# A change to a kernel

A Trainium2 kernel in raw Bass. Each change is traced through the code before it is run; then its result is given, and at the end why.

## The inputs

From the reference program:

~~~python
D_MODEL = 2048
BATCH = 1
SEQ = 256
DEPTH = 1
CHUNK = 64
Q_BLOCK = 128
SB_HEADS = 8
SB_HEAD_DIM = 128
D_SB = SB_HEADS * SB_HEAD_DIM
D_CONV = D_MODEL // 2
CONV_WIDTH = 31
D_FF = 4 * D_MODEL
EPS = 1e-6
IN_SPLITS = (D_SB, D_SB, D_SB, D_CONV, D_CONV, D_MODEL, D_MODEL)
D_IN = sum(IN_SPLITS)
MEM_LEN = 256
RMS_EPS = 1e-6
DN_HEAD_DIM = 128
DN_WIDTH = D_MODEL // 2
DN_HEADS = DN_WIDTH // DN_HEAD_DIM
DN_CONV = 4
DN_CHUNK = 64
RW_HEAD_DIM = 64
RW_WIDTH = D_MODEL - DN_WIDTH
RW_HEADS = RW_WIDTH // RW_HEAD_DIM
RW_DECAY_LORA = 64
RW_AAA_LORA = 64
RW_GATE_LORA = 128
RW_GN_EPS = 64e-5
DN_COLS = 4 * DN_WIDTH + 2 * DN_HEADS
RW_COLS = 3 * RW_WIDTH + RW_DECAY_LORA + RW_AAA_LORA + RW_GATE_LORA
IN_COLS = DN_COLS + RW_COLS
XA_HEADS = 4
XA_HEAD_DIM = 128
XA_WIDTH = XA_HEADS * XA_HEAD_DIM
FFN_HIDDEN = 4 * D_MODEL
_drawn_inputs = setup_inputs
def setup_inputs(seed=0):
    out = dict(first_inputs(seed))
    for name, value in second_inputs(seed + 1).items():
        if name != "x":
            out[name + "_2"] = value
    return out
def setup_inputs(seed=0):
    import zlib
    import numpy as np
    out = dict(_drawn_inputs(seed))
    spreads = {}
    factors = {'g_conv_ln': 3.865,
     'b_conv_ln': 4.654,
     'g_post_mix': 3.362,
     'g_pre_mlp': 3.772,
     'g_post_mlp': 4.06,
     'mix_norm_w_2': 4.854,
     'dn_norm_w_2': 64.0,
     'rw_w2_2': 64.0,
     'rw_a0_2': 5.393,
     'rw_a2_2': 5.964,
     'rw_k_k_2': 64.0,
     'rw_k_a_2': 8.0,
     'rw_ln_w_2': 175.908,
     'rw_ln_b_2': 200.0,
     'xa_norm_w_2': 42.911,
     'mem_norm_w_2': 43.053,
     'ffn_norm_w_2': 35.328,
     'final_norm_w_2': 21.082}
    for name, (base, spread) in spreads.items():
        noise = np.random.default_rng([zlib.crc32(name.encode()), seed]).standard_normal(out[name].shape)
        drawn = base * np.exp(spread * noise) if base else spread * noise
        out[name] = jnp.asarray(drawn.astype(out[name].dtype))
    for name, factor in factors.items():
        out[name] = (out[name] * factor).astype(out[name].dtype)
    return out
~~~

## The kernel

This version passes the check below. Parts that the changes do not touch are left out, as marked.

~~~python
from contextlib import ExitStack
import numpy as np
import concourse.bass as bass
from concourse import mybir
F32 = mybir.dt.float32
F32R = mybir.dt.float32r
ALU = mybir.AluOpType
ACT = mybir.ActivationFunctionType
AX = mybir.AxisListType
P = 128
T = 256
D = 2048
DT = D // P
EPS = 1e-6
PAD = 4
COLS = T + PAD
# ... lines 17 to 39 left out
LEVELS = 7
HALF = P // 2
# ... lines 42 to 47 left out
    before = (i[:, None] < i[None, :]).astype(np.float32)
# ... lines 49 to 51 left out
    return np.concatenate([np.eye(P, dtype=np.float32), np.ones((P, P), np.float32), later, before, big, incl, head],
                          axis=1)
# ... lines 54 to 60 left out
    out.append(np.concatenate([np.eye(HALF, dtype=np.float32)] * 2, axis=0))
    return np.stack(out, axis=1)
# ... lines 63 to 65 left out
        self.k0, self.x_from, self.bias, self.tiles, self.norm = k0, x_from, bias, tiles, norm
        self.tokens = kind in ("tokens", "tokens add")
        self.last = self.tokens and k0 == (FF_PIECES - 1) * D
# ... lines 69 to 71 left out
        self.b0, self.s0, self.sum0, self.sq0 = plan.blocks, plan.slabs, plan.sums, plan.squares
# ... lines 73 to 88 left out
class Steps:
    def __init__(self, sem, names):
        self.sem, self.names, self.n = sem, names, 0
    def at(self, name, r=0):
        return r * len(self.names) + self.names.index(name) + 1
    def done(self, ins, name, r=0):
        self.n += 1
        assert self.at(name, r) == self.n, (name, r, self.names[(self.n - 1) % len(self.names)])
        ins.then_inc(self.sem, 1)
    def wait(self, eng, name, r=0):
        eng.wait_ge(self.sem, self.at(name, r))
# ... lines 100 to 103 left out
def build_program(nc, a, out):
    plan = Plan()
    ctx = ExitStack()
    with ctx:
# ... lines 108 to 115 left out
        def sem(name):
            return ctx.enter_context(nc.semaphore(name))
# ... lines 118 to 130 left out
        work = at("work", [P, 64, COLS], F32)
# ... lines 132 to 141 left out
        def v1(name, i=0):
# ... lines 143 to 181 left out
        att_z, att_zs, att_ln, att_sp, att_s, att_t = [sem("att_" + n) for n in ("z", "zs", "ln", "sp", "s", "t")]
# ... lines 183 to 185 left out
        ln_sum, ln_mid, ln_sq, ln_var, ln_std = [sem("ln_" + n) for n in ("sum", "mid", "sq", "var", "std")]
# ... lines 187 to 195 left out
        def dve_link(ins):
            seq["dve"] += 1
            ins.then_inc(dve_seq, 1)
            nc.vector.wait_ge(dve_seq, seq["dve"])
# ... lines 200 to 203 left out
        def run_blocks(eng, n, unroll, body, after=None, each=None):
# ... lines 205 to 260 left out
        def take_half(act, g, i, v):
# ... lines 262 to 269 left out
            else:
                for t in range(2):
                    c = g.bias + 2 * (i * g.unroll + v) + t
                    ins = nc.scalar.activation(half[:, t], pg[:, par, t, T:2 * T], ACT.Identity,
                                               bias=vec[:, bass.ds(c, 1)])
                ins.then_inc(half_out, 1)
        def gemm_act(act, g, after=None, follows=None, each=None, left=0, after_first=False):
# ... lines 277 to 364 left out
        def gemm_dve(dve, g, after=None, follows=None, each=None, left=0, ahead=None):
# ... lines 366 to 377 left out
        def tokens_slab(pe, g, par, j, slot, s):
            first, last = j == 0, j == g.groups - 1
# ... lines 380 to 395 left out
        def gemm_pe(pe, g, after=None, x_tiles=None, of=None, each=None, begun=0):
# ... lines 397 to 451 left out
        def first_act(act, j):
            act.wait_ge(resid_in[j], 16)
            for k in range(4 * j, 4 * j + 4):
                nc.scalar.activation(xb[:, k, 0:T], resid[:, k], ACT.Copy, scale=v1("g_pre_mix", k)).then_inc(first_hi, 1)
# ... lines 456 to 475 left out
        def norm_root(act, n):
# ... lines 477 to 481 left out
            nc.scalar.activation(rs[:, :], rs[:, :], ACT.Exp, scale=-0.5).then_inc(norm_rs, 1)
# ... lines 483 to 500 left out
        def mem_act(act, k):
# ... lines 502 to 504 left out
            nc.scalar.activation(xb[:, k, 0:T], work[:, MEM + k, PAD:COLS], ACT.Copy,
                                 scale=v2("mem_norm_w_2", k)).then_inc(mem_hi, 1)
# ... lines 507 to 511 left out
        def mem_root_act(act):
# ... lines 513 to 515 left out
            nc.scalar.activation(rs_mem, rs_mem, ACT.Exp, scale=-0.5).then_inc(mem_rs, 1)
# ... lines 517 to 558 left out
        def token_std_act(act, g, n):
# ... lines 560 to 564 left out
            nc.scalar.activation(token_std, token_tot, ACT.Sqrt, scale=1.0 / D, bias=EPS).then_inc(token_sd, 1)
# ... lines 566 to 623 left out
        def gained_act(act, n, m, gain, k):
            nc.scalar.activation(xa[:, k, 0:T], resid[:, k], ACT.Copy, scale=gain(k)).then_inc(norm_hi, 1)
# ... lines 626 to 689 left out
        def y_weight_act(act, k, weight):
            y = work[:, YS + k, PAD:COLS]
            nc.scalar.activation(y, y, ACT.Copy, scale=weight(k)).then_inc(y_weighted, 1)
# ... lines 693 to 711 left out
        def y_scale_dve(dve, e, q, n):
            norm_rs_dve(dve, n)
            dve.wait_ge(y_weighted, DT * e + 4 * q + 4)
            root = rs
            nc.vector.tensor_tensor(y4(q), y4(q), root[:, None, :].to_broadcast([P, 4, T]), ALU.mult).then_inc(y_ready, 1)
# ... lines 717 to 727 left out
        def next_act(act, e, n, q, weight):
            if not e:
                wait_added(act, e, q)
            for k in range(4 * q, 4 * q + 4):
                if e:
                    act.wait_ge(acc_tile, k + 1)
                nc.scalar.activation(xa[:, k, 0:T], resid[:, k], ACT.Copy, scale=weight(k)).then_inc(norm_hi, 1)
# ... lines 735 to 810 left out
        def att_act(act, m):
# ... lines 812 to 817 left out
            if m % 2 == 0:
# ... lines 819 to 825 left out
                act_link(nc.scalar.activation(la[:, :], la[:, :], ACT.Exp, scale=-1.0))
                nc.scalar.activation(la[:, :], la[:, :], ACT.Ln, bias=1.0).then_inc(att_ln, 1)
            else:
                act.wait_ge(att_t, h + 1)
                nc.scalar.activation(la[:, :], zs[:, :], ACT.Exp).then_inc(att_a, 1)
        def att_dve(dve, m):
# ... lines 832 to 838 left out
            if m % 2 == 0:
# ... lines 840 to 844 left out
                dve_link(nc.vector.scalar_tensor_tensor(out=la[:, :], in0=zs[:, :], scalar=0.0, in1=la[:, :],
                                                        op0=ALU.max, op1=ALU.add))
                nc.vector.tensor_tensor(diag(la), diag(la), both("before"), ALU.mult).then_inc(att_sp, 1)
            else:
                dve.wait_ge(att_s, h + 1)
                dve_link(nc.vector.tensor_tensor(zs[:, :], zs[:, :], ps[1][:, 0:3 * P], ALU.subtract))
# ... lines 851 to 869 left out
        def ln_act(act, m):
# ... lines 871 to 873 left out
            if m == 2:
                act.wait_ge(ln_var, 1)
                act_link(nc.scalar.activation(rs[:, :], ps[1][:, 0:T], ACT.Ln, scale=1.0 / CV, bias=EPS))
                nc.scalar.activation(rs[:, :], rs[:, :], ACT.Exp, scale=-0.5).then_inc(ln_std, 1)
            if m in (3, 4):
                act.wait_ge(ln_y, 1)
                for c in range(4 * (m - 3), 4 * (m - 2)):
                    ins = nc.scalar.activation(work[:, 16 + c, PAD:COLS], work[:, TY + c, PAD:COLS], ACT.Sigmoid,
                                               scale=v1("g_conv_ln", c), bias=v1("b_conv_ln", c))
# ... lines 883 to 890 left out
        def ln_dve(dve, m):
# ... lines 892 to 895 left out
            if m == 3:
                dve.wait_ge(ln_y, 1)
                for c in range(8):
                    ins = nc.vector.tensor_scalar(work[:, TK + c, PAD:COLS], work[:, TY + c, PAD:COLS],
                                                  v1("g_conv_ln", c), v1("b_conv_ln", c), ALU.mult, ALU.add)
# ... lines 901 to 910 left out
        def pair(x, m, a0=0, a1=T):
            return x[:, 2 * m:2 * m + 2, a0:a1]
        def gate_act(act, t0, m, done):
            nc.scalar.activation(pair(gates(t0), m), pair(gates(t0), m), ACT.Sigmoid).then_inc(done, 1)
        def merge_act(act, m):
            if m >= 0:
                act.wait_ge(merged, m + 1)
                nc.scalar.activation(pair(xa, m), pair(gates(TGS), m), ACT.Copy).then_inc(merged_hi, 1)
        def merge_dve(dve, m):
            if m >= 1:
                dve.wait_ge(merged_hi, m)
                nc.vector.tensor_tensor(pair(xa, m - 1, T, 2 * T), pair(gates(TGS), m - 1),
                                        pair(xa, m - 1).bitcast(F32), ALU.subtract).then_inc(x_ready, 2)
            if m < 8:
                dve.wait_ge(evacuated, g_cvo.b0 + m + 3)
                nc.vector.tensor_tensor(pair(gates(TGS), m), pair(gates(TGS), m), pair(gates(TGC), m),
# ... lines 927 to 935 left out
        DQ, DK, DV, DZ, RR, RK, RV, RL, RG, GA, GB = 0, 8, 16, 24, 32, 40, 48, 56, 57, 58, 59
        g_dn = Gemm(plan, "dn", w2in, D, 0, 1024, xa, "normed", (work, DQ, PAD), norm=4)
        g_gab = Gemm(plan, "gab", w2in, D, 4096, BW, xa, "normed", (work, GA, PAD), tiles=1, norm=4)
        g_vz = Gemm(plan, "dn vz", w2in, D, 1024, 3072, xa, "normed", (work, DK, PAD), norm=4)
# ... lines 940 to 954 left out
        masks = over("masks", [P, LEVELS, HALF], "work", 60 * COLS * 4)
        dnc = over("dnc", [P, 24, T], "xb", 0)
        slot = lambda name, n: over(name, [P, 8, P], "xb", 4096 * n)
        dn_at_, dn_n, dn_e, dn_v = (slot(f"dn_{x}", n) for n, x in ((0, "attn"), (1, "n"), (6, "e"), (7, "v")))
        dn_xx = over("dn_xx", [P, 2, 2, 4, HALF], "xb", 4096 * 2)
        dn_xt = slot("dn_xt", 3)
        dn_nm, dn_tt = (over(f"dn_{x}", [P, 8, HALF], "xb", 4096 * n) for n, x in ((4, "nm"), (5, "tt")))
        dn_eq = over("dn_eq", [P, 4, P], "xb", 4096 * 2)
# ... lines 963 to 996 left out
        rw_xx = [over(f"rw_xx{c}", [P, 2, 2, 4, HALF], "xa", byte) for c, byte in enumerate((8192, 12288, 28672))]
# ... lines 998 to 1004 left out
        rw_g2 = over("rw_g2", [P, 1024], "xa", 20480)
        xs = over("xs", [P, 8, T], "work", 16 * COLS * 4)
# ... lines 1007 to 1015 stand in the diff
        half4 = lambda n: ps[n][:, 0:T].rearrange("p (b c) -> p b c", b=4)
        upper4 = lambda n: ps[2 * n][:, T:2 * T].rearrange("p (b c) -> p b c", b=4)
        update = lambda n: p4[:, 2 * n:2 * n + 2, T:T + P].rearrange("p x (b c) -> p x b c", b=4)
# ... lines 1019 to 1027 left out
        swapped = ((LOW, HIGH), (HIGH, LOW))
        def inverse_pe(pe, S, r, upper, nm, xx, tt):
            last = LEVELS - 1
# ... lines 1031 to 1037 stand in the diff
                        if l == last:
                            ins = nc.tensor.matmul(half4(2 * n)[LOW, m], lhsT=upper[:, 4 * n + m], rhs=xx[LOW, n, 0, m],
                                                   start=True, stop=True)
                            continue
                        for h, o in swapped:
                            if l:
                                ins = nc.tensor.matmul(half4(2 * n)[o, m], lhsT=nm[l % len(nm)][h, 4 * n + m], rhs=xx[h, n, 0, m],
                                                       start=True, stop=True)
                            else:
                                ins = nc.tensor.matmul(half4(2 * n)[h, m], lhsT=nm[0][h, 4 * n + m], rhs=const("ident")[h, h],
                                                       start=True, stop=True)
                    S.pe.done(ins, f"t{l}{s_}", r)
# ... lines 1050 to 1052 left out
                for s_, (n, four) in FOUR.items():
                    S.act.wait(pe, f"t{l}{s_}", r)
                    for m in range(4):
                        if l == last:
                            ins = nc.tensor.matmul(upper4(n)[LOW, m], lhsT=tt[LOW, 4 * n + m], rhs=xx[LOW, n, 1, m],
# ... lines 1058 to 1065 left out
                    S.pe.done(ins, f"u{l}{s_}", r)
                yield
        def inverse_act(act, S, r, xx, tt, xt):
            yield
            for l in range(1, LEVELS):
                h = slice(0, P) if l + 1 < LEVELS else LOW
                for s_, (n, four) in FOUR.items():
                    S.pe.wait(act, f"t{l}{s_}", r)
                    if l > 1:
                        S.pe.wait(act, f"u{l - 1}{s_}", r)
                    S.act.done(nc.scalar.activation(tt[h, four], half4(2 * n)[h], ACT.Copy), f"t{l}{s_}", r)
                if l + 1 == LEVELS:
                    S.dve.wait(act, f"u{l - 1}b", r)
                    for h, o in swapped:
                        ins = nc.scalar.activation(xt[h, :, h].rearrange("p (n m) c -> p n m c", n=2), xx[o, :, 1], ACT.Copy)
                    S.act.done(ins, "xt", r)
                yield
                yield
        mask = lambda l: masks[:, l, None, :].to_broadcast([P, 4, HALF])
        eye = masks[:, LEVELS - 1, None, :].to_broadcast([P, 4, HALF])
        def inverse_m0_dve(S, r, n_, nm):
            for s_, (n, four) in FOUR.items():
                S.dve.done(nc.vector.tensor_tensor(nm[0][:, four], n_[:, four, LOW], mask(0), ALU.mult), f"m0{s_}", r)
        def inverse_x0_dve(dve, S, r, nm, xx):
            S.dve.wait(dve, "m0b", r)
            for h, o in swapped:
                ins = nc.vector.tensor_tensor(xx[o, :, 1], masks[h, LEVELS - 1, None, None, :].to_broadcast([HALF, 2, 4, HALF]),
                                              nm[0][h].rearrange("p (n m) c -> p n m c", n=2), ALU.subtract)
            dve_link(ins)
        def inverse_dve(dve, S, r, n_, nm, xx, xt):
            last = LEVELS - 1
# ... lines 1097 to 1105 stand in the diff
                if not l:
                    continue
                for s_, (n, four) in FOUR.items():
                    S.dve.wait(dve, f"u{l - 1}{s_}", r)
                    S.pe.wait(dve, f"u{l}{s_}", r)
                    if l < last:
                        x = both_alternate(xx, n, l)
                        ins = nc.vector.tensor_tensor(x, x, update(n).rearrange("p x b (q s) -> p x (b q) s", s=1 << l),
                                                      ALU.subtract)
                    else:
# ... lines 1116 to 1121 stand in the diff
                self.pe, self.dve, self.act = (Steps(sem(f"{name}_{e}"), x) for e, x in
                                               (("pe", pe), ("dve", dve), ("act", act)))
        all4 = p4[:, :, :].rearrange("p a (b c) -> p (a b) c", b=2)
        dn_tap, dn_acc, dn_sig, dn_silu = [sem("dn_" + n) for n in ("tap", "acc", "sig", "silu")]
        z_sig, z_done = sem("z_sig"), sem("z_done")
        dn_block = lambda m: g_dn.b0 + m if m < g_dn.blocks else g_vz.b0 + m - g_dn.blocks
        conv_at = lambda m: {10: 22, 11: 18}.get(m, 2 * m)
        def silu_dve(dve, m):
# ... lines 1130 to 1135 stand in the diff
            for j in range(1, 4):
                for c in (2 * m, 2 * m + 1):
                    acc = dnc[:, conv_at(m) + c % 2]
# ... lines 1139 to 1147 left out
        def tap_act(act, m):
            act.wait_ge(evacuated, dn_block(m) + 3)
            if m == 11:
                act.wait_ge(dn_silu, 10)
            for c in (2 * m, 2 * m + 1):
                ins = nc.scalar.activation(dnc[:, conv_at(m) + c % 2], work[:, c, PAD - 3:PAD - 3 + T], ACT.Copy,
                                           scale=v2("dn_conv_w_2", c))
            ins.then_inc(dn_tap, 1)
        def conv_act(act, m):
            act.wait_ge(dn_acc, m + 1)
            pair = slice(2 * m, 2 * m + 2)
            nc.scalar.activation(work[:, pair, PAD:COLS], dnc[:, conv_at(m):conv_at(m) + 2], ACT.Sigmoid).then_inc(dn_sig, 1)
# ... lines 1160 to 1163 left out
                act.wait_ge(z_done, v)
            nc.scalar.activation(shift_d[:, :, :], z_pair(v), ACT.Sigmoid).then_inc(z_sig, 1)
        def z_dve(dve, v):
# ... lines 1167 to 1174 stand in the diff
                z_dve(dve, v - 9)
        def vz_act(act, v):
            if 1 <= v <= 8:
# ... lines 1178 to 1180 left out
            if v < 8:
                tap_act(act, 4 + v)
            if v == 4:
# ... lines 1184 to 1190 stand in the diff
        def l2_square(act, pair):
            act.wait_ge(dn_silu, pair + 5)
            for h in (2 * pair, 2 * pair + 1):
                ins = nc.scalar.activation(l2_sq(h), work[:, DQ + h:DQ + h + 9:8, PAD:COLS], ACT.Square)
            L2.act.done(ins, f"sq{pair % 2}", pair // 2)
        def l2_sum(pe, b):
            L2.act.wait(pe, "sq1", b)
            for n in range(4):
                ins = nc.tensor.matmul(ps[n].rearrange("p (a b) -> p a b", a=2), lhsT=const("ones"), rhs=l2_sq(4 * b + n),
                                       start=True, stop=True)
            L2.pe.done(ins, "sum", b)
# ... lines 1202 to 1219 stand in the diff
            act.wait_ge(masks_in, 32)
            GT.act.done(nc.scalar.activation(gb, ga, ACT.Sigmoid), "beta")
            GT.dve.wait(act, "dt")
            act_link(nc.scalar.activation(s8, ga, ACT.Abs))
            act_link(nc.scalar.activation(s8, s8, ACT.Exp, scale=-1.0))
            GT.act.done(nc.scalar.activation(s8, s8, ACT.Ln, bias=1.0), "ln")
            GT.act.done(nc.scalar.activation(ea[0:2 * DN_H, :], al[:, 0:1], ACT.Exp), "ea")
            yield from skip(9)
            GT.pe.wait(act, "gc")
            GT.act.done(nc.scalar.activation(eg, ps[3][:, 0:16], ACT.Exp), "eg")
# ... lines 1230 to 1236 left out
        def gates_dve(dve):
# ... lines 1238 to 1241 left out
            GT.act.wait(dve, "ln")
# ... lines 1243 to 1252 left out
            GT.act.wait(dve, "eg")
            GT.dve.done(nc.vector.tensor_copy(gc, ps[3][:, 0:16]), "gc")
            GT.dve.wait(dve, "gc")
# ... lines 1256 to 1262 stand in the diff
            GT.dve.wait(pe, "g")
            GT.act.wait(pe, "beta")
            for c in range(2):
                for n, x in enumerate((s8, gb)):
# ... lines 1267 to 1277 left out
            L2.act.wait(pe, "ln", 0)
            l2_sum(pe, 1)
# ... lines 1280 to 1287 stand in the diff
            return work[:, tile, PAD + c * P:PAD + (c + 1) * P]
        def dn_pe(pe, r):
            H = 4 * r
# ... lines 1291 to 1293 left out
            else:
                L2.act.wait(pe, "ln", 1)
            for n, (hh, c) in enumerate(units):
                col = gc[:, 8 * c + H + hh:8 * c + H + hh + 1]
                nc.tensor.transpose(q2(0, n), col.to_broadcast([P, P]), const("ident"))
            for n, (hh, c) in enumerate(units):
                col = gt[:, 16 + 8 * c + H + hh:16 + 8 * c + H + hh + 1]
                ins = nc.tensor.transpose(q2(2, n), col.to_broadcast([P, P]), const("ident"))
# ... lines 1302 to 1308 stand in the diff
                ins = nc.tensor.matmul(q2(0, n), lhsT=k, rhs=k, start=True, stop=True)
# ... lines 1310 to 1315 stand in the diff
            yield
            DN.dve.wait(pe, "n2", r)
            pe.wait_ge(dn_silu, 10 + 2 * r)
            for n, (hh, c) in enumerate(units):
                ins = nc.tensor.transpose(q2(2, n), chunk(DV + H + hh, c), const("ident"))
            DN.pe.done(ins, "v", r)
            DN.dve.wait(pe, "attn", r)
            for hh in range(4):
                ins = nc.tensor.transpose(q2(0, hh), chunk(DK + H + hh, 0), const("ident"))
# ... lines 1325 to 1327 left out
            yield from inverse_pe(pe, DN, r, dn_n[LOW, :, HIGH], [dn_nm], dn_xx, dn_tt)
            DN.act.wait(pe, "xt", r)
            DN.dve.wait(pe, f"u{LEVELS - 1}b", r)
            for hh in range(4):
                ins = nc.tensor.matmul(q2(0, hh), lhsT=dn_xt[:, 2 * hh], rhs=dn_v[:, 2 * hh], start=True, stop=True)
            DN.pe.done(ins, "v0", r)
            yield
            DN.act.wait(pe, "v0", r)
            for hh in range(4):
                ins = nc.tensor.matmul(q2(1, hh), lhsT=dn_k0[:, hh], rhs=dn_v0[:, hh], start=True, stop=True)
            DN.pe.done(ins, "s1", r)
            yield
            DN.act.wait(pe, "s1", r)
            for hh in range(4):
                ins = nc.tensor.matmul(q2(2, hh), lhsT=chunk(DK + H + hh, 1), rhs=dn_s1[:, hh], start=True, stop=True)
# ... lines 1343 to 1345 left out
            for hh in range(4):
                ins = nc.tensor.matmul(q2(3, hh), lhsT=dn_xt[:, 2 * hh + 1], rhs=dn_v[:, 2 * hh + 1], start=True, stop=True)
# ... lines 1348 to 1353 stand in the diff
                nc.tensor.matmul(o(1), lhsT=dn_s1[:, hh], rhs=chunk(DQ + H + hh, 1), start=True, stop=False)
                ins = nc.tensor.matmul(o(1), lhsT=dn_v1[:, hh], rhs=dn_at_[:, 2 * hh + 1], start=False, stop=True)
            DN.pe.done(ins, "o", r)
            yield
        def dn_act(act, r):
            H = 4 * r
            DN.pe.wait(act, "row", r)
            for n, (hh, c) in enumerate(units):
                col = gc[:, 8 * c + H + hh:8 * c + H + hh + 1]
                ins = nc.scalar.activation(dn_e[:, n], quad(0)[:, n], ACT.Relu, scale=-1.0, bias=col)
            DN.act.done(ins, "min", r)
            DN.act.wait(act, "min", r)
            DN.act.done(nc.scalar.activation(dn_e[:, :, :], dn_e[:, :, :], ACT.Exp, scale=-1.0), "e", r)
            DN.act.done(nc.scalar.activation(dn_eq[:, :, :], quad(0)[:, 1:8:2, :], ACT.Exp), "eq", r)
            yield from skip(4 if r else 5)
            DN.pe.wait(act, "v", r)
            for n, (hh, c) in enumerate(units):
                beta = gt[:, 16 + 8 * c + H + hh:16 + 8 * c + H + hh + 1]
                ins = nc.scalar.activation(dn_v[:, n], quad(2)[:, n], ACT.Copy, scale=beta)
            DN.act.done(ins, "v", r)
            DN.pe.wait(act, "k", r)
            for hh in range(4):
                ins = nc.scalar.activation(dn_k0[:, hh], quad(0)[:, hh], ACT.Copy, scale=dn_e[:, 2 * hh, P - 1:P])
            DN.act.done(ins, "k", r)
            yield
            for i, _ in enumerate(inverse_act(act, DN, r, dn_xx, dn_tt, dn_xt)):
# ... lines 1380 to 1382 left out
            four = lambda n: ps[n].rearrange("p (b c) -> p b c", b=4)
            for name, bank, to in (("v0", 0, dn_v0), ("s1", 1, dn_s1), ("v1", 3, dn_v1)):
                DN.pe.wait(act, name, r)
                DN.act.done(nc.scalar.activation(to[:, :, :], four(bank), ACT.Copy), name, r)
                yield
                if name == "s1":
                    yield
            yield
        def dn_dve(dve, r):
            H = 4 * r
            if not r:
                dve_link(nc.vector.memset(dn_xt[HIGH, :, LOW], 0.0))
            yield
            DN.act.wait(dve, "e", r)
            DN.dve.done(nc.vector.tensor_tensor(dn_e[:, :, :], dn_e[:, :, :],
                                                const("incl")[:, None, :].to_broadcast([P, 8, P]), ALU.mult), "mask", r)
            yield from skip(1 if r else 2)
            DN.dve.wait(dve, "mask", r)
            DN.pe.wait(dve, "kk", r)
            DN.dve.done(nc.vector.tensor_tensor(dn_n[:, :, :], quad(0), dn_e[:, :, :], ALU.mult), "n", r)
            DN.dve.wait(dve, "n", r)
            nc.vector.tensor_tensor(dn_n[LOW], dn_n[LOW], quad(2)[LOW], ALU.mult)
            DN.dve.done(nc.vector.tensor_tensor(dn_n[HIGH, :, LOW], dn_n[HIGH, :, HIGH], quad(2)[HIGH, :, HIGH], ALU.mult),
                        "n2", r)
# ... lines 1407 to 1423 stand in the diff
            DN.pe.wait(dve, "m1", r)
            for hh in range(4):
                ins = nc.vector.scalar_tensor_tensor(out=dn_v[:, 2 * hh + 1], in0=quad(2)[:, hh],
                                                     scalar=nbeg[:, 8 + H + hh:8 + H + hh + 1], in1=dn_v[:, 2 * hh + 1],
# ... lines 1428 to 1430 left out
            yield
            DN.pe.wait(dve, "o", r)
# ... lines 1433 to 1438 stand in the diff
            for j in range(8):
                ins = nc.tensor.matmul(all4[:, j], lhsT=const(ones), rhs=src[:, j], start=True, stop=True)
            return ins
        def dnf_pe(pe):
            yield
            DF.act.wait(pe, "sq")
            DF.pe.done(eight("ones", dn_sq), "sum")
            yield
        def dnf_act(act):
# ... lines 1448 to 1450 left out
            DF.pe.wait(act, "sum")
            DF.act.done(nc.scalar.activation(dn_rr[:, :, :], all4, ACT.Ln, scale=1.0 / 128, bias=EPS), "ln")
            DF.act.wait(act, "ln")
            DF.act.done(nc.scalar.activation(dn_rr[:, :, :], dn_rr[:, :, :], ACT.Exp, scale=-0.5), "root")
            yield
        def dnf_dve(dve):
            yield from skip(3)
            DF.act.wait(dve, "root")
# ... lines 1459 to 1479 left out
        def rest_of(gen):
            for _ in gen:
                pass
        rw_r, rw_k, rw_v = (work[:, t:t + 8, PAD:COLS] for t in (RR, RK, RV))
        RP = Trio("rwp", ["wa0", "wa1", "kk", "bonus", "bt", "vt01", "vt23", "b2"],
                  ["scan0", "scan1", "sc", "k", "kk", "ba", "alpha", "beta", "bonus", "kappa", "rho", "bn", "bn3"],
                  ["tanh", "wa0", "wa1", "kkr", "sq", "kf", "max", "ln", "root", "em", "ep", "bonus", "bt", "kt", "vt01",
# ... lines 1487 to 1494 left out
        def shift_dve(dve, g, first, shifted, m):
            dve.wait_ge(evacuated, g.b0 + m + 3)
            t0 = first + 2 * m
            dve_link(nc.vector.tensor_tensor(shift_d[:, :, :], work[:, t0:t0 + 2, PAD - 1:COLS - 1],
# ... lines 1499 to 1510 left out
        def rw_turn_pe(out, x, odd):
            if not odd:
                return nc.tensor.transpose(out, x, const("ident"))
            for p, h in enumerate((LOW, HIGH)):
                ins = nc.tensor.matmul(out[h], lhsT=x[:, (HIGH, LOW)[p]], rhs=const("ident"), start=True, stop=True)
# ... lines 1516 to 1521 left out
        def rwp_pe(pe):
            DF.act.wait(pe, "ln")
            pe.wait_ge(lora_in, 16 * 4)
            RP.act.wait(pe, "tanh")
            for h in range(2):
                if h:
                    RP.act.wait(pe, "wa0")
                for j in range(4):
                    for n, half_ in enumerate((slice(0, 64), slice(64, P))):
# ... lines 1531 to 1545 left out
            for n, src in enumerate((rw_beta, rw_k)):
# ... lines 1547 to 1553 left out
        def rwp_act(act):
            def gates_in(h):
                RP.pe.wait(act, f"wa{h}")
                for j in range(4):
                    i = 4 * h + j
                    nc.scalar.activation(rw_c[:, 2 * i:2 * i + 2, 1:P + 1], all4[:, j].rearrange("p (c t) -> p c t", c=2),
                                         ACT.Sigmoid, bias=v2("rw_w0_2", i))
                    ins = nc.scalar.activation(rw_a[:, i], all4[:, 4 + j], ACT.Sigmoid, bias=v2("rw_a0_2", i))
# ... lines 1562 to 1570 left out
            for j in range(8):
                ins = nc.scalar.activation(rw_kk[:, j], rw_k[:, j], ACT.Copy, scale=v2("rw_k_k_2", j))
# ... lines 1573 to 1578 left out
            for j in range(8):
                ins = nc.scalar.activation(rw_kf[:, j], rw_a[:, j], ACT.Identity, scale=v2("rw_k_a_2", j),
                                           bias=omka[:, j:j + 1])
# ... lines 1582 to 1584 left out
            RP.act.done(nc.scalar.activation(rw_d[:, :, :], all4, ACT.Relu, bias=-1e-24), "max")
            RP.act.wait(act, "max")
            RP.act.done(nc.scalar.activation(rw_d[:, :, :], rw_d[:, :, :], ACT.Ln, bias=1e-24), "ln")
            yield
            RP.act.wait(act, "ln")
            RP.act.done(nc.scalar.activation(rw_d[:, :, :], rw_d[:, :, :], ACT.Exp, scale=-0.5), "root")
            yield
            RP.dve.wait(act, "sc")
            RP.act.done(nc.scalar.activation(rw_em[:, :, :], rw_c[:, :, :], ACT.Exp, scale=RW_DECAY), "em")
            yield
            RP.dve.wait(act, "k")
            RP.act.done(nc.scalar.activation(rw_ep[:, :, :], rw_c[:, :, :], ACT.Exp, scale=-RW_DECAY), "ep")
# ... lines 1597 to 1605 left out
        def rwp_dve(dve):
# ... lines 1607 to 1627 left out
            RP.act.wait(dve, "root")
# ... lines 1629 to 1663 left out
        TOP = LEVELS - 1
# ... lines 1665 to 1669 left out
        RX = Steps(sem("rw_x0"), ["cut", "eye", "x0"])
# ... lines 1671 to 1690 left out
        def rw_inverse_pe(pe, r):
            x = rw_xx[r % 3]
            for l in range(1, TOP):
                for s_, (n, four) in FOUR.items():
# ... lines 1695 to 1697 left out
                    else:
                        RX.wait(pe, "x0", r)
# ... lines 1700 to 1731 left out
        def rw_inverse_dve(dve, r):
            x = rw_xx[r % 3]
            for l in range(1, TOP):
                yield
                for s_, (n, four) in FOUR.items():
# ... lines 1737 to 1739 left out
                    last = l + 1 == TOP
# ... lines 1741 to 1830 left out
        def tail_pe(pe, r):
# ... lines 1832 to 1841 left out
            RT.act.wait(pe, "s1", r)
# ... lines 1843 to 1927 left out
        def tail_act(act, r):
# ... lines 1929 to 1940 left out
            RT.pe.wait(act, "s1", r)
# ... lines 1942 to 1944 left out
            RT.act.wait(act, "s1", r)
# ... lines 1946 to 2044 left out
        def rwn_pe(pe):
# ... lines 2046 to 2051 left out
            RN.act.wait(pe, "ln")
# ... lines 2053 to 2058 left out
        def rwn_act(act):
# ... lines 2060 to 2065 left out
            RN.act.wait(act, "ln")
# ... lines 2067 to 2070 left out
        def rwn_dve(dve):
# ... lines 2072 to 2076 left out
            RN.act.wait(dve, "root")
# ... lines 2078 to 2093 left out
        XA_ = Trio("xat", ["s0", "v", "p0", "p1", "s1", "o0", "o1", "p2", "o2", "p3", "o3"],
                   ["nmax0", "div0", "div1", "p0", "p1", "nmax1", "lo0", "lo1", "div2", "p2", "div3", "p3", "lo2", "lo3"],
                   ["exp0", "exp1", "v", "hi0", "hi1", "exp2", "exp3", "hi2", "hi3"])
        four = lambda q: slice(4 * q, 4 * q + 4)
        two = lambda h: slice(2 * h, 2 * h + 2)
# ... lines 2099 to 2165 left out
        def xat_exp(act, h):
            XA_.dve.wait(act, f"nmax{h // 2}")
            for i in range(2 * h, 2 * h + 2):
                ins = nc.scalar.activation(xs[:, i], all4[:, i], ACT.Exp, scale=XA_D ** -0.5, bias=xm[:, i:i + 1],
# ... lines 2170 to 2192 left out
        def xat_max(dve, q):
            XA_.pe.wait(dve, f"s{q}")
            dve_link(nc.vector.tensor_reduce(xm[:, four(q)], all4[:, four(q)], AX.X, ALU.max))
            XA_.dve.done(nc.vector.tensor_scalar(xm[:, four(q)], xm[:, four(q)], -XA_D ** -0.5, None, ALU.mult), f"nmax{q}")
        def xat_div(dve, h):
            inverse = xm[:, 8 + 2 * h:10 + 2 * h]
            XA_.act.wait(dve, f"exp{h}")
            dve_link(nc.vector.reciprocal(inverse, inverse))
# ... lines 2201 to 2231 left out
        def _(sp):
# ... lines 2233 to 2249 left out
        def _(pool):
# ... lines 2251 to 2259 left out
                    mem_pool(pool, 2 * k + 1)
            norm_pool(pool, 1, mem_pairs)
            for q in (1, 3):
# ... lines 2263 to 2268 stand in the diff
                pool.dma_start(rw_lw[h][64:P, :], a["rw_a2_2"][:, 512 * h:512 * h + 512]).then_inc(lora_in, 16)
            for r in range(4):
                rw_pool(pool, r)
# ... lines 2272 to 2279 left out
        def _(act):
# ... lines 2281 to 2302 left out
            for c in range(8):
                ins = nc.scalar.activation(work[:, TB + c, PAD:COLS], work[:, TB + c, PAD:COLS], ACT.Sigmoid,
                                           bias=v1("b_in", 32 + c))
# ... lines 2306 to 2350 left out
            root = root_later(act, 2, 3)
            for g, n in zip(ff1, ff1[1:] + [g_dn]):
                gemm_act(act, g, token_beside_act(act, g) if g is ff1[-1] else None, follows=n,
                         each=step_of(root) if g is ff1[0] else None, left=2 if n is g_dn else 0, after_first=n is g_dn)
# ... lines 2355 to 2391 left out
            root = ffn_steps()
            for g, n in zip(ff2, ff2[1:] + [None]):
                gemm_act(act, g, token_beside_act(act, g) if g is ff2[-1] else None, follows=n,
                         each=step_of(root) if g is ff2[0] else None)
# ... lines 2396 to 2398 left out
            for h in range(2):
                x = outs[:, 0, 4 * h:4 * h + 4]
                nc.scalar.activation(x, x, ACT.Copy, scale=token_inv[:, 0:1]).then_inc(out_act, 1)
        @block.vector
        def _(dve):
# ... lines 2404 to 2407 left out
            dve_link(nc.vector.memset(work[:, :, 0:PAD], 0.0))
# ... lines 2409 to 2411 left out
            def first_norm():
                yield from fold_steps(dve, 0, 0)
                yield from skip(11)
                for k in range(DT + 2):
# ... lines 2416 to 2419 left out
                    if k < DT:
                        if k >= 2:
                            dve.wait_ge(x_ready, DT + k - 1)
                        nc.vector.scalar_tensor_tensor(out=x_tmp[:, k % 2], in0=resid[:, k], scalar=v1("g_pre_mix", k),
# ... lines 2424 to 2430 left out
            dve_link(nc.vector.memset(u[:, :, 0:UPAD], 0.0))
            dve.wait_ge(glu_sig, 1)
            for c in range(8):
                ins = nc.vector.scalar_tensor_tensor(out=u[:, c, UPAD:UCOLS], in0=work[:, TA + c, PAD:COLS],
                                                     scalar=v1("b_in", 24 + c), in1=work[:, TB + c, PAD:COLS],
                                                     op0=ALU.add, op1=ALU.mult)
            dve_link(ins)
# ... lines 2438 to 2552 left out
        def _(pe):
# ... lines 2554 to 2652 left out
~~~

## The check

Each version is built for the chip and then run in the instruction-level simulator with its race detector on. The run must end, and the outputs must be finite and agree with the reference within bounds. A version can fail by a data race, a semaphore race, a deadlock, NaN or inf, wrong values, a read of memory that it has not written, or a refusal by the build. The simulator fills memory that was never written with NaN and refuses most reads of bytes that still belong to an earlier tile.

## Change 1, to the kernel above

~~~diff
--- before.py
+++ after.py
@@ -1007,9 +1007,8 @@
         xp = over("xp", [P, 8, T], "work", 16 * COLS * 4 + 8192)
         xv = over("xv", [P, 4, 2, P], "work", 16 * COLS * 4 + 16384)
         inv_pe = [x + s_ for l in range(LEVELS) for x in ([f"t{l}", f"u{l}"] if l else ["t0"]) for s_ in "ab"]
-        inv_dve = ["m0a", "m0b", "m1a", "u0a", "m1b", "u0b"]
-        for l in range(1, LEVELS):
-            inv_dve += ([f"m{l + 1}a", f"m{l + 1}b"] if l + 2 < LEVELS else []) + [f"u{l}a", f"u{l}b"]
+        inv_dve = ["m0a", "m0b"] + [f"u{l}{s_}" for l in range(LEVELS) for s_ in "ab"]
+        inv_pool = [f"m{l}{s_}" for l in range(1, LEVELS - 1) for s_ in "ab"]
         inv_act = [f"t{l}{s_}" for l in range(1, LEVELS) for s_ in "ab"] + ["xt"]
         FOUR = {"a": (0, slice(0, 4)), "b": (1, slice(4, 8))}
         LOW, HIGH = slice(0, HALF), slice(HALF, P)
@@ -1031,7 +1030,7 @@
             for l in range(LEVELS):
                 for s_, (n, four) in FOUR.items():
                     if l < last:
-                        S.dve.wait(pe, f"m{l}{s_}", r)
+                        (S.pool if l else S.dve).wait(pe, f"m{l}{s_}", r)
                     if l:
                         S.dve.wait(pe, f"u{l - 1}{s_}", r)
                     for m in range(4):
@@ -1097,9 +1096,6 @@
             for l in range(LEVELS):
                 for s_, (n, four) in FOUR.items():
                     S.pe.wait(dve, f"t{l}{s_}", r)
-                    if l + 1 < last:
-                        S.dve.done(nc.vector.tensor_tensor(nm[0][:, four], n_[:, four, LOW], mask(l + 1), ALU.mult),
-                                   f"m{l + 1}{s_}", r)
                     if not l:
                         S.dve.done(nc.vector.tensor_tensor(xx[:, n, 0], eye, half4(2 * n), ALU.subtract), f"u0{s_}", r)
                 yield
@@ -1116,6 +1112,11 @@
                         ins = nc.vector.tensor_scalar(xt[LOW, four, HIGH], upper4(n)[LOW], -1.0, None, ALU.mult)
                     S.dve.done(ins, f"u{l}{s_}", r)
                 yield
+        def mask_pool(pool, S, r, l, n_, nm):
+            S.dve.wait(pool, "n2", r)
+            for s_, (n, four) in FOUR.items():
+                S.pe.wait(pool, f"t{l - 1}{s_}", r)
+                S.pool.done(nc.gpsimd.tensor_tensor(nm[0][:, four], n_[:, four, LOW], mask(l), ALU.mult), f"m{l}{s_}", r)
         class Trio:
             def __init__(self, name, pe, dve, act, pool=None):
                 self.pool = Steps(sem(f"{name}_pool"), pool) if pool else None
@@ -1130,6 +1131,12 @@
             pair = slice(2 * m, 2 * m + 2)
             dve.wait_ge(dn_sig, m + 1)
             nc.vector.tensor_tensor(work[:, pair, PAD:COLS], work[:, pair, PAD:COLS],
+                                    dnc[:, conv_at(m):conv_at(m) + 2], ALU.mult).then_inc(dn_silu, 1)
+        def silu_pool(pool, m):
+            pair = slice(2 * m, 2 * m + 2)
+            pool.wait_ge(dn_sig, m + 1)
+            pool.wait_ge(dn_silu, m)
+            nc.gpsimd.tensor_tensor(work[:, pair, PAD:COLS], work[:, pair, PAD:COLS],
                                     dnc[:, conv_at(m):conv_at(m) + 2], ALU.mult).then_inc(dn_silu, 1)
         def conv_dve(dve, m):
             dve.wait_ge(dn_tap, m + 1)
@@ -1167,8 +1174,6 @@
             dve.wait_ge(z_sig, v + 1)
             nc.vector.tensor_tensor(z_pair(v), z_pair(v), shift_d[:, :, :], ALU.mult).then_inc(z_done, 1)
         def vz_dve(dve, v):
-            if 1 <= v <= 8:
-                silu_dve(dve, 3 + v)
             if v < 8:
                 conv_dve(dve, 4 + v)
             if v >= 9:
@@ -1184,7 +1189,8 @@
                 l2_square(act, 3)
             if v >= 9:
                 z_act(act, v - 9)
-        L2 = Trio("l2", ["sum"], ["done"], ["sq0", "sq1", "ln", "root"])
+        L2 = Trio("l2", ["sum"], ["k"], ["sq0", "sq1", "ln", "root"], ["q"])
+        L2K = Steps(sem("l2_k1"), ["k"])
         GT = Trio("gates2", ["t", "gc"], ["dt", "soft", "g", "t", "gc", "nbeg"], ["beta", "ln", "ea", "eg"])
         l2_rn = work[:, RV:RV + 8, PAD:COLS]
         l2_sq = lambda h: work[:, RR + 2 * h:RR + 2 * h + 2, PAD:COLS]
@@ -1202,18 +1208,29 @@
         def l2_log(act, b):
             L2.pe.wait(act, "sum", b)
             if b:
-                L2.dve.wait(act, "done", b - 1)
+                L2.dve.wait(act, "k", b - 1)
+                L2.pool.wait(act, "q", b - 1)
             L2.act.done(nc.scalar.activation(l2_rn, all4, ACT.Ln, bias=EPS), "ln", b)
         def l2_root(act, b):
             L2.act.wait(act, "ln", b)
-            L2.act.done(nc.scalar.activation(l2_rn, l2_rn, ACT.Exp, scale=-0.5), "root", b)
-        def l2_scale(dve, b):
-            L2.act.wait(dve, "root", b)
-            dve.wait_ge(dn_silu, 2 * b + 6)
-            q, k = (work[:, t + 4 * b:t + 4 * b + 4, PAD:COLS] for t in (DQ, DK))
-            nc.vector.scalar_tensor_tensor(out=q, in0=q, scalar=128 ** -0.5, in1=l2_rn[:, 0:8:2],
-                                           op0=ALU.mult, op1=ALU.mult)
-            L2.dve.done(nc.vector.tensor_tensor(k, k, l2_rn[:, 1:8:2], ALU.mult), "done", b)
+            q, k = l2_rn[:, 0:8:2], l2_rn[:, 1:8:2]
+            nc.scalar.activation(q, q, ACT.Exp, scale=-0.5, bias=float(-0.5 * np.log(128.0)))
+            L2.act.done(nc.scalar.activation(k, k, ACT.Exp, scale=-0.5), "root", b)
+        def l2_scale_k_dve(dve):
+            L2.act.wait(dve, "root", 0)
+            dve.wait_ge(dn_silu, 6)
+            k = work[:, DK:DK + 4, PAD:COLS]
+            L2.dve.done(nc.vector.tensor_tensor(k, k, l2_rn[:, 1:8:2], ALU.mult), "k", 0)
+        def l2_scale_q_pool(pool, b):
+            L2.act.wait(pool, "root", b)
+            pool.wait_ge(dn_silu, 2 * b + 6)
+            q = work[:, DQ + 4 * b:DQ + 4 * b + 4, PAD:COLS]
+            L2.pool.done(nc.gpsimd.tensor_tensor(q, q, l2_rn[:, 0:8:2], ALU.mult), "q", b)
+        def l2_scale_k_pool(pool):
+            L2.act.wait(pool, "root", 1)
+            pool.wait_ge(dn_silu, 8)
+            k = work[:, DK + 4:DK + 8, PAD:COLS]
+            L2K.done(nc.gpsimd.tensor_tensor(k, k, l2_rn[:, 1:8:2], ALU.mult), "k")
         ga, gb, s8 = work[0:2 * DN_H, GA, PAD:COLS], work[0:2 * DN_H, GB, PAD:COLS], dn_s8[0:2 * DN_H, :]
         def gates_act(act):
             blocks_out(act, g_gab)
@@ -1256,7 +1273,7 @@
             GT.dve.done(nc.vector.scalar_tensor_tensor(out=nbeg, in0=gt[:, 16:32], scalar=-1.0, in1=eg, op0=ALU.mult,
                                                        op1=ALU.mult), "nbeg")
             yield from skip(10)
-            l2_scale(dve, 0)
+            l2_scale_k_dve(dve)
             yield from skip(4)
         def gates_pe(pe):
             yield from skip(5)
@@ -1280,8 +1297,8 @@
             yield from skip(2)
         DN = Trio("dn",
                   ["row", "kk", "kq", "v", "k"] + inv_pe + ["v0", "s1", "m1", "v1", "o"],
-                  ["mask", "n", "n2", "attn", "qg"] + inv_dve + ["rhs1", "o"],
-                  ["min", "e", "eq", "v", "k"] + inv_act + ["v0", "s1", "v1"])
+                  ["mask", "n", "n2", "attn"] + inv_dve + ["rhs1", "o"],
+                  ["min", "e", "eq", "v", "k"] + inv_act + ["v0", "s1", "v1"], ["qg"] + inv_pool)
         quad = lambda n: p4[:, n:n + 2, :].rearrange("p a (b c) -> p (a b) c", b=4)
         units = [(hh, c) for hh in range(4) for c in range(2)]
         def chunk(tile, c):
@@ -1302,7 +1319,9 @@
             DN.pe.done(ins, "row", r)
             yield from skip(2 if r else 3)
             if not r:
-                L2.dve.wait(pe, "done", 0)
+                L2.dve.wait(pe, "k", 0)
+            else:
+                L2K.wait(pe, "k")
             DN.act.wait(pe, "eq", r)
             for n, (hh, c) in enumerate(units):
                 k = chunk(DK + H + hh, c)
@@ -1310,6 +1329,7 @@
             DN.pe.done(ins, "kk", r)
             yield
             DN.dve.wait(pe, "n", r)
+            L2.pool.wait(pe, "q", r)
             for n, (hh, c) in enumerate(units):
                 ins = nc.tensor.matmul(q2(0, n), lhsT=chunk(DK + H + hh, c), rhs=chunk(DQ + H + hh, c), start=True, stop=True)
             DN.pe.done(ins, "kq", r)
@@ -1348,6 +1368,7 @@
             DN.pe.done(ins, "v1", r)
             yield
             DN.act.wait(pe, "v1", r)
+            DN.pool.wait(pe, "qg", r)
             for hh in range(4):
                 o = lambda c: p4[:, hh // 2, (hh % 2) * T + c * P:(hh % 2) * T + (c + 1) * P]
                 nc.tensor.matmul(o(0), lhsT=dn_v0[:, hh], rhs=dn_at_[:, 2 * hh], start=True, stop=True)
@@ -1407,17 +1428,12 @@
             DN.pe.wait(dve, "kq", r)
             DN.dve.done(nc.vector.tensor_tensor(dn_at_[:, :, :], quad(0), dn_e[:, :, :], ALU.mult), "attn", r)
             yield
-            DN.act.wait(dve, "eq", r)
-            q1 = work[:, DQ + H:DQ + H + 4, PAD + P:COLS]
-            DN.dve.done(nc.vector.tensor_tensor(q1, q1, dn_eq[:, :, :], ALU.mult), "qg", r)
-            yield
-            DN.dve.wait(dve, "qg", r)
+            yield
+            DN.dve.wait(dve, "n2", r)
             inverse_m0_dve(DN, r, dn_n, [dn_nm])
             inverse_x0_dve(dve, DN, r, [dn_nm], dn_xx)
             yield
-            for i, _ in enumerate(inverse_dve(dve, DN, r, dn_n, [dn_nm], dn_xx, dn_xt)):
-                if i == 5 and not r:
-                    l2_scale(dve, 1)
+            for _ in inverse_dve(dve, DN, r, dn_n, [dn_nm], dn_xx, dn_xt):
                 yield
             yield
             yield
@@ -1433,6 +1449,31 @@
             DN.dve.done(nc.vector.tensor_copy(work[:, DQ + H:DQ + H + 4, PAD:COLS],
                                               p4[:, 0:2, :].rearrange("p a (b c) -> p (a b) c", b=2)), "o", r)
             yield
+        def decayed_q_pool(pool, r):
+            H = 4 * r
+            DN.act.wait(pool, "eq", r)
+            DN.pe.wait(pool, "kq", r)
+            L2.pool.wait(pool, "q", r)
+            q1 = work[:, DQ + H:DQ + H + 4, PAD + P:COLS]
+            DN.pool.done(nc.gpsimd.tensor_tensor(q1, q1, dn_eq[:, :, :], ALU.mult), "qg", r)
+        def dn_pool(pool):
+            for m in range(4, 8):
+                silu_pool(pool, m)
+            l2_scale_q_pool(pool, 0)
+            silu_pool(pool, 8)
+            silu_pool(pool, 9)
+            decayed_q_pool(pool, 0)
+            for l in range(1, LEVELS - 1):
+                mask_pool(pool, DN, 0, l, dn_n, [dn_nm])
+                if l == 2:
+                    silu_pool(pool, 10)
+                if l == 4:
+                    silu_pool(pool, 11)
+                    l2_scale_k_pool(pool)
+            l2_scale_q_pool(pool, 1)
+            decayed_q_pool(pool, 1)
+            for l in range(1, LEVELS - 1):
+                mask_pool(pool, DN, 1, l, dn_n, [dn_nm])
         DF = Trio("dnf", ["sum"], ["o1", "o2", "lo"], ["sq", "ln", "root", "hi"])
         dn_o = work[:, DQ:DQ + 8, PAD:COLS]
         def eight(ones, src):
@@ -2263,6 +2304,7 @@
                 y_add_pool(pool, 0, q)
             blocks_out(pool, g_mv)
             pool.dma_start(a["kv"], work[:, 0:8, PAD:COLS]).then_inc(kv_out, 16)
+            dn_pool(pool)
             pool.wait_ge(dn_silu, 12)
             for h in range(2):
                 pool.dma_start(rw_lw[h][0:64, :], a["rw_w2_2"][:, 512 * h:512 * h + 512]).then_inc(lora_in, 16)
~~~

### Trace

1. The diff, hunk by hunk.
 - `inv_dve` loses m1 to m5; the new `inv_pool` holds m1a to m5b.
 - `inverse_pe` waits for `m{l}` on `S.pool` when l > 0.
 - `inverse_dve` loses the mask multiply into `nm[0]`.
 - `mask_pool` does that multiply on GpSimd, reading `n_` and `masks` and writing `nm[0]`.
 - `silu_pool` is new, and `vz_dve` loses its silu calls.
 - `L2` gets the dve step "k" and the pool step "q"; `L2K` is a new semaphore.
 - `l2_log` and `l2_root` change, and `l2_scale` splits over DVE and Pool, with 128^-0.5 folded into the Exp bias.
 - `DN` moves "qg" from dve to pool.
 - `dn_pe` gains waits on `L2K`, `L2.pool` "q" and `DN.pool` "qg".
 - `dn_dve` loses the qg multiply, its waits, and `l2_scale(dve, 1)`.
 - `decayed_q_pool` and `dn_pool` are new, and `dn_pool(pool)` is called after the kv DMA.

2. Step lists against issue order. LEVELS = 7, so last = 6 and PE waits for m0 to m5. `inv_pool` covers l = 1..5. The Pool order in `dn_pool` is qg, m1a, m1b, ..., m5b for r = 0, then the same for r = 1, which is 11 steps each. That matches `["qg"] + inv_pool`, so the assert in `done` holds. On DVE the order is mask, n, n2, attn, m0a, m0b, u0a, u0b, ..., u6a, u6b, rhs1, o, and the new list agrees. The pool step "q" of L2 runs once for b = 0 and once for b = 1. The dve step "k" runs only for b = 0, and `L2K` serves b = 1.

3. Legality of the operands on GpSimd. `mask_pool` reads `dn_n` and `masks` and writes `dn_nm`, all SBUF. `silu_pool` uses `work` and `dnc`, also SBUF. `l2_scale_q_pool` and `decayed_q_pool` use `work`, `l2_rn` and `dn_eq`. None is in PSUM, which the Trainium skill's page on PSUM forbids to GpSimd. This check closes.

4. The Exp bias. exp(-0.5·ln(x) - 0.5·ln 128) equals 128^-0.5 · x^-0.5. The old code multiplied q by 128^-0.5 and by the root, so the value is unchanged.

5. The silu counter. Pool's `silu_pool` for m = 4 waits for `dn_silu` >= 4, left by DVE's m = 0..3, and m = 11 waits for 11. Increments from the two engines are therefore ordered. `tap_act` at m = 11 waits for 10, which Pool's m = 9 supplies before `decayed_q_pool(pool, 0)`. The slot `conv_at(11) = 18` is the slot of m = 9, and that wait covers its reuse.

6. The removed DVE block in `dn_dve`. It held `DN.act.wait(dve, "eq", r)`, the multiply of q1 by `dn_eq`, and then `DN.dve.wait(dve, "qg", r)` before `inverse_m0_dve` and `inverse_x0_dve`. The new code waits for "n2" there. Does anything on the DVE side still depend on the end of the read of `dn_eq`? The addresses decide whether this matters:
 `dn_xx = over("dn_xx", [P, 2, 2, 4, HALF], "xb", 4096 * 2)`
 `dn_eq = over("dn_eq", [P, 4, P], "xb", 4096 * 2)`
 Both begin at byte 8192 of xb. `dn_eq` takes 4·128·4 = 2048 bytes, 8192 to 10239. `dn_xx` takes 2·2·4·64·4 = 4096 bytes, 8192 to 12287. Within it `xx[:, 0, 0]` is 8192 to 9215 and `xx[:, 0, 1]` is 9216 to 10239. Both lie inside `dn_eq`.

7. The writers of those bytes, for r = 0. `inverse_x0_dve` writes `xx[o, :, 1]`, whose n = 0 part is bytes 9216 to 10239, that is `dn_eq` for hh = 2 and 3. It waits only for "m0b". Before it DVE has waited for kq (for attn) and n2. Pool's `decayed_q_pool` reads all of `dn_eq` after "eq", PE's "kq" and its own "q". Both therefore start from kq and run on different engines.
 Could a later edge order them? The only printed wait on `DN.pool` "qg" is in `dn_pe` before the "o" matmuls, long after x0. PE's wait for `m1a` on Pool does imply that qg is counted, since both are on one semaphore. It comes at l = 1, though, while x0 comes before u0 and does not depend on t1. So x0 may overwrite `dn_eq` while, or before, Pool reads it.

8. A second writer of the same bytes. `S.dve.done(nc.vector.tensor_tensor(xx[:, n, 0], eye, half4(2 * n), ALU.subtract), f"u0{s_}", r)` with n = 0 writes 8192 to 9215, the `dn_eq` of hh = 0 and 1. It waits for PE's t0a, which at l = 0 waits for `S.dve` m0a and for nothing on Pool. This write is unordered with qg too. If Pool is late, q1 takes inverse data in place of the decay, so wrong values could follow as well; on any schedule the two accesses have no ordering edge.

9. `nm[0]`, formerly written by DVE alone. `inverse_x0_dve` reads `nm[0][h]` for all eight units after m0b. The new `mask_pool` for l = 1 waits for "n2" and PE's `t0a`, then writes `nm[0][:, 0:4]`. `t0a` needs only m0a. PE can finish t0a while DVE is still in m0b or x0, so Pool may overwrite units 0 to 3 before x0 has read them. x0 ends in `dve_link`, on `dve_seq`, and has no named step for Pool. In the old code this multiply sat on DVE behind that link. For half b, `t0b` implies m0b but not x0, so it is open as well. At l = 2, t1 waits for u0, which follows x0 on DVE, so later levels close.

10. Progress of the other Pool waits, briefly. `l2_scale_k_pool` waits for root 1 and `l2_log(1)` waits for "k" of b = 0 and "q" of b = 0. The "k" and "q" of b = 0 come before Pool's first blocking wait on the inverse. The interleaving of ACT's generators lies partly in lines left out, so a hang is neither shown nor excluded there. PE's wait for qg before "o" closes the q1 write against the last matmuls.

11. Weighing. Step lists, operands and the scale fold hold. Two orderings were carried by DVE's own queue and its wait for qg, and moving the work to Pool dropped both: `dn_eq` against `dn_xx` on the same bytes of xb, and x0's read of `nm[0]` against Pool's m1. Neither has a printed edge, and the first is unordered on every schedule. Wrong values are possible but depend on timing, and a hang is only unresolved. The forecast is that the race detector reports a data race, most likely between Pool's read of `dn_eq` and DVE's write of `dn_xx`.

Verdict before the run: it fails with a data race (chance of passing: 4 in 100).

### Result

The version failed with a data race.

~~~text
RaceCondition: Single-core race (core 0)
WRITE(dn_nm_75) without proper synchronization with prior op READ(dnc_68) which is Pool instruction #66, but this WRITE is only synchronized with Pool instructions through #65.
Prior Instruction I-3170 :  PL TensorTensor wait:S[dn_silu]>=8 out=[dt.float32@work_59_set+4164:[[16640, 128], [260, 2], [1, 256]]] in=[dt.float32@work_59_set+4164:[[16640, 128], [260, 2], [1, 256]], dt.float32@dnc_68_set+4096:[[6144, 128], [1, 512]]] op=AluOpType.mult  update:S[dn_silu]++1
Current Instruction I-10353 : DVE TensorTensor wait:S[dn_dve]>=3 out=[dt.float32@dn_nm_75_set:[[512, 128], [1, 256]]] in=[dt.float32@dn_n_70_set:[[1024, 128], [128, 4], [1, 64]], dt.float32@masks_67_set:[[448, 128], [0, 4], [1, 64]]] op=AluOpType.mult  update:S[dn_dve]++1
Prior Instruction Traceback:
  File 
~~~

## Trying a fix

DVE's m0a writes `dn_nm` before Pool's #66 is known done. The prior READ is `silu_pool` for m = 8: tiles 16 and 17 of `dnc`, bytes 16384 to 18431 of xb, exactly `dn_nm`. Moving silu off DVE removed queue order; DVE has only the edge through kq, counting #65. m0a needs m = 8's completion. Waiting for Pool's "qg" supplies it, as Pool issues silu 8, silu 9, qg; it also orders `dn_eq` before `dn_xx` (steps 7 and 8). A `dn_silu` wait would miss that. Step 9's `nm[0]` needs Pool behind u0a, which follows x0's link. Pool's q scale for b = 1 reads `l2_rn` after m5, where no inverse edge of r = 0 counts it; likely left-out RV evacuations reuse those tiles, so it moves ahead of m5.

~~~diff
--- before.py
+++ after.py
@@ -1114,5 +1114,5 @@
                 yield
         def mask_pool(pool, S, r, l, n_, nm):
-            S.dve.wait(pool, "n2", r)
+            S.dve.wait(pool, "u0a", r)
             for s_, (n, four) in FOUR.items():
                 S.pe.wait(pool, f"t{l - 1}{s_}", r)
@@ -1431,4 +1431,5 @@
             yield
             DN.dve.wait(dve, "n2", r)
+            DN.pool.wait(dve, "qg", r)
             inverse_m0_dve(DN, r, dn_n, [dn_nm])
             inverse_x0_dve(dve, DN, r, [dn_nm], dn_xx)
@@ -1471,5 +1472,5 @@
                     silu_pool(pool, 11)
                     l2_scale_k_pool(pool)
-            l2_scale_q_pool(pool, 1)
+                    l2_scale_q_pool(pool, 1)
             decayed_q_pool(pool, 1)
             for l in range(1, LEVELS - 1):
~~~

The qg wait puts m0, x0 and u0 behind the Pool reads of `dnc` and `dn_eq`; u0a puts m1 behind x0. u0a needs no Pool mask, and the moved q scale waits on nothing its neighbour k scale does not; step counts stay valid. The new risk is a deadlock if m = 9's sigmoid needs DVE work issued after m0. Left-out overlays or evacuations may also hide another race. A pass is somewhat likelier than not. Chance of passing: 60 in 100.

The patched version passed the check.

The run confirms that the three hunks together pass, without a hang; it was not run on a chip. The qg and u0a waits cure the unordered pairs. Of the Pool reads of `dnc`, the qg wait covers silu 8 and 9; silu 10 and 11 come after it and read tiles that neither `dn_nm` nor `dn_xx` shares. The qg wait also holds m0a behind silu 9 and the q1 multiply, giving up that overlap. Moving the q scale for b = 1 rests on a guess at left-out evacuations; no run shows it was needed, and no hunk was tested alone.

## Why change 1 failed

Before the change `vz_dve` issued silu 8 on DVE, ahead of m0a in DVE's own queue, which the Trainium skill's page on PSUM calls strict FIFO, and DVE's wait for "qg" before m0a covered it. PE's wait for `dn_silu` before "v" gates neither n2 nor m0a. The rule comes from the code's overlays: a write to reused bytes must be ordered, by one edge or a chain of them, after every earlier reader on another engine.

A chip could be harmed: the skill's architecture page says that engines run in parallel and synchronise only through semaphores, so silu could read mask data (not run).

The trace in hindsight. The outcome was right, but the reported pair was missed. Steps 6 to 8 decided it with `dn_eq` against `dn_xx`, and step 9 added x0 against m1. Both lack edges in the code, and the patched version orders both; no run reported either.

Step 5 tested only the counter and the slot of m = 11, never which overlay shares the bytes of m = 8.

False: step 11, "Two orderings were carried by DVE's own queue and its wait for qg", since a third, silu 8 before m0a, was lost too. Its "most likely between Pool's read of `dn_eq` and DVE's write of `dn_xx`" is wrong: the pair is `dnc` and `dn_nm`.

Step 10 left a hang open over left-out lines. The failure does not settle it; the passing run shows none in the patched version.

To carry over. When work moves from one engine's queue to another, list the bytes of every operand it reads or writes, overlays included. For each conflicting access on another engine, earlier or later, that the old queue had ordered, find a semaphore edge or a chain of edges that orders the two.
